# A change to a kernel

A Trainium2 kernel in raw Bass. Each change is traced through the code before it is run; then its result is given, and at the end why.

## The inputs

From the reference program:

~~~python
D_MODEL = 1024
BATCH = 1
SEQ = 256
DEPTH = 2
MLSTM_INNER = 2 * D_MODEL
MLSTM_HEADS = 4
MLSTM_HEAD_DIM = MLSTM_INNER // MLSTM_HEADS
MLSTM_CONV = 4
QKV_BLOCK = 4
MLSTM_CHUNK = 128
S5_GROUP = 16
S5_GROUPS = D_MODEL // S5_GROUP
S5_STATE = 64
S5_CHUNK = 128
DT_MIN = 0.001
DT_MAX = 0.1
D_FF = 2816
N_EXPERTS = 8
TOP_K = 2
N_EVEN = (DEPTH + 1) // 2
N_ODD = DEPTH // 2
DEEPNORM_ALPHA = (2 * DEPTH) ** 0.25
DEEPNORM_BETA = (8 * DEPTH) ** -0.25
LN_EPS = 1e-5
GRID_W = 64
CTX_LEN = 256
N_MIXERS = 3
EPS = 1e-6
ROPE_BASE = 10000.0
Q_BLOCK = 128
N_MOD = 6
MLA_HEADS = 8
MLA_NOPE = 128
MLA_ROPE = 64
MLA_V = 128
MLA_Q_RANK = 384
MLA_KV_RANK = 256
HG_HEADS = 8
HG_DK = D_MODEL // HG_HEADS
HG_DV = D_MODEL // HG_HEADS
HG_CHUNK = 64
DF_HEADS = 8
DF_DQK = D_MODEL // (2 * DF_HEADS)
DF_DV = 2 * DF_DQK
D_FF_2 = -(-(8 * D_MODEL) // (3 * 256)) * 256
N_MLA = (DEPTH + N_MIXERS - 1) // N_MIXERS
N_HG = (DEPTH + N_MIXERS - 2) // N_MIXERS
N_DF = DEPTH // N_MIXERS
def setup_inputs(seed=0):
    out = dict(first_inputs(seed))
    for name, value in second_inputs(seed + 1).items():
        if name != "x":
            out[name + "_2"] = value
    return out
def setup_inputs(seed=0):
    import zlib
    import numpy as np
    out = dict(_drawn_inputs(seed))
    spreads = {}
    factors = {'ada_b': 3.279,
     'ln_mix_g': 2.729,
     'ln_mix_b': 2.83,
     'ln_ffn_g': 2.924,
     'ln_ffn_b': 2.824,
     'mlstm_conv_b': 6.962,
     'mlstm_norm_w': 8.0,
     'mlstm_skip': 8.0,
     's5_lambda_re': 64.0,
     's5_lambda_im': 40.512,
     's5_b_re': 64.0,
     's5_b_im': 64.0,
     's5_c_re': 46.016,
     's5_c_im': 64.0,
     's5_log_dt': 55.424,
     's5_b_glu': 6.132,
     'norm1_w_2': 7.053,
     'norm2_w_2': 6.452,
     'mla_q_norm_w_2': 8.0,
     'mla_kv_norm_w_2': 8.0,
     'mla_qn_w_2': 8.0,
     'mla_qr_w_2': 8.0,
     'mla_kn_w_2': 8.0,
     'mla_kr_w_2': 8.0,
     'hg_o_norm_w_2': 27.082}
    for name, (base, spread) in spreads.items():
        noise = np.random.default_rng([zlib.crc32(name.encode()), seed]).standard_normal(out[name].shape)
        drawn = base * np.exp(spread * noise) if base else spread * noise
        out[name] = jnp.asarray(drawn.astype(out[name].dtype))
    for name, factor in factors.items():
        out[name] = (out[name] * factor).astype(out[name].dtype)
    return out
~~~

## The kernel

This version passes the check below. Parts that the changes do not touch are left out, as marked.

~~~python
from contextlib import ExitStack
import numpy as np
import concourse.bass as bass
from concourse import mybir
P = 128
F32 = mybir.dt.float32
ALU = mybir.AluOpType
ACT = mybir.ActivationFunctionType
AX = mybir.AxisListType
D = 1024
T = 256
DC = D // P
# ... lines 13 to 18 left out
DH = DI // NH
# ... lines 20 to 22 left out
FC = FF // P
FSTEPS = FC // 2
NE = 8
SLOTS = P
PAIR_STEPS = 2 * FSTEPS
# ... lines 28 to 30 left out
AH = 8
NOPE, ROPE = 128, 64
QR, KVR = 384, 256
ATT_SCALE = (NOPE + ROPE) ** -0.5
RING = 6
# ... lines 36 to 42 stand in the diff
    parts = {}
    def put(name, a):
        full = np.zeros((P, a.shape[1]), np.float32)
        full[: a.shape[0]] = a
        parts[name] = full
    put("ident", np.eye(P))
    put("ones", np.ones((P, P)))
    put("block4", (p[:, None] // 4 == np.arange(32)[None]).astype(np.float32))
    s = p[:, None, None] + P * np.arange(2)[None, :, None]
    put("causal", np.where(s <= np.arange(T)[None, None], 0.0, -1e30).reshape(P, 2 * T))
    put("partial", (p[:, None] % 32 == np.arange(2)[None]).astype(np.float32))
# ... lines 54 to 56 left out
    put("before", np.tile((np.arange(NE)[None] < np.arange(NE)[:, None]).reshape(1, -1), (P, 1)))
    rows = T // 64
    row = np.repeat(np.arange(rows, dtype=np.float32), 64)
    col = np.tile(np.arange(64, dtype=np.float32), rows)
    inv = np.power(np.float32(10000.0), -np.arange(0, 32, 2, dtype=np.float32) / np.float32(32)).astype(np.float32)
    ar, ac = row[:, None] * inv, col[:, None] * inv
    ang = np.concatenate([ar, ar, ac, ac], axis=-1).astype(np.float32)
    put("rope_cos", np.cos(ang).T)
    put("rope_sin", np.sin(ang).T)
    rot = np.zeros((ROPE, ROPE), np.float32)
    for i in range(16):
        rot[i, 16 + i] = -1
        rot[16 + i, i] = 1
# ... lines 70 to 80 stand in the diff
    where, at = {}, 0
    for name, a in parts.items():
        where[name] = (at, at + a.shape[1])
        at += a.shape[1]
    return np.concatenate(list(parts.values()), 1).astype(np.float32), where
# ... lines 86 to 104 left out
def mla_sequence():
    seq, waiting = [], []
    for m, (kind, h, n) in enumerate(MLA_ITEMS):
        seq += [("P", m, c) for c in range(n)]
        if waiting:
            seq.append(("S", waiting.pop(), 0))
        waiting.append(m)
        if kind == "kr":
            seq.append(("S", waiting.pop(), 0))
        if kind == "kn" and h % 4 == 3:
            seq += [("V", h // 4, a) for a in range(4)]
    seq.append(("S", waiting.pop(), 0))
# ... lines 117 to 129 left out
TILES = [("ada_a", 12), ("m_in", 16), ("ada_b", 36), ("m_out", 8), ("ffn0", 3 * FSTEPS), ("ada_c", 48), ("glu", 8),
         ("moe", 3 * FSTEPS * NE), ("mla_in", 3), ("mla_uq", 3), ("mla_ukv", 2), ("mla_o", 4),
         ("ffn2", 34), ("hg_z", 8), ("hg_q", 4), ("hg_i", 4), ("hg_g", 4), ("hg_o", 4),
         ("ffn3", 3 * FSTEPS)]
JOBS = [("params", 5), ("xT", 4), ("m_fold", 4), ("m_in", 16), ("m_qk", 16), ("m_fsel", 1),
        ("m_v", 8), ("m_cT", 1), ("m_rows", NH), ("m_head", 4 * NH),
        ("m_out", 4), ("ln0", 3), ("ffn0", 2 * FSTEPS), ("ln1", 3), ("s_bT", 4), ("s_cT", 4),
        ("s_pair", NPAIR), ("glu", 8), ("ln2", 3), ("router", 1), ("u_tok", 4), ("gateT", 1),
# ... lines 138 to 145 stand in the diff
    tile_of, job_of = reserve(TILES), reserve(JOBS)
    with ExitStack() as ctx:
        signals = {}
        def S(name):
            if name not in signals:
                signals[name] = ctx.enter_context(nc.semaphore(name))
            return signals[name]
        def sb(name, shape, scope=ctx):
            return scope.enter_context(nc.sbuf_tensor(name, shape, F32))
# ... lines 155 to 158 left out
        psum = ctx.enter_context(nc.psum_tensor("psum", [P, 8, BANK], F32))
        ring = sb("ring", [P, RING, SLOT])
        cst = sb("cst", [P, const.shape[1] - 2 * P])
# ... lines 162 to 167 left out
        small = sb("small", [P, 64])
        stat = sb("stat", [P, 2, T])
        zeros = sb("zeros", [P, P])
        router_w = sb("router_w", [P, DC, NE])
        one = sb("one", [P, 3])
        ln_eps, rms_eps = one[:, 1:2], one[:, 2:3]
        inverse_std = small[:, 8:12]
        ln_affine = small[:, 24:56].rearrange("p (i c) -> p i c", c=DC)
        def c_(name):
            a, b = cols[name]
            return cst[:, a:b]
        ident, ones = c_("ident"), c_("ones")
        def c_one(n):
            return ones[:, 0:1].broadcast_to([P, n])
# ... lines 182 to 185 left out
        def wait_free(pe, j, it=None, per=0):
            if it is not None or j // NB > 0:
                pe.wait_ge(bank_out[j % NB], val(j // NB, it, per // NB))
        def wait_full(eng, j, it=None, per=0):
            eng.wait_ge(bank_full[j % NB], val(j // NB + 1, it, per // NB))
        def full(ins, j):
            ins.then_inc(bank_full[j % NB], 1)
        def out_of(ins, j):
            ins.then_inc(bank_out[j % NB], 1)
        def wait_out(eng, j, it=None, per=0):
            eng.wait_ge(bank_out[j % NB], val(j // NB + 1, it, per // NB))
        def bank(j):
            return psum[:, j % NB, :]
# ... lines 199 to 254 left out
        act_in = sb("act_in", [P, DC, T])
# ... lines 256 to 327 left out
        T2 = 2 * T
        a2 = sb("a2", [P, DC, T2], second)
        ctxT = sb("ctxT", [P, DC, T], second)
# ... lines 331 to 361 left out
        hid2 = sb("hid2", [P, FC, T2], work)
        sil2 = sb("sil2", [P, 2, T2], work)
# ... lines 364 to 366 left out
        lf = sb("lf", [P, 2, AH, T2], work)
        kf = sb("kf", [P, 2, AH, T2], work)
        itok = sb("itok", [P, 4, D], work)
        ework2 = sb("ework2", [P, 2, AH, T], work)
        lbs = sb("lbs", [P, 3, 16], work)
# ... lines 372 to 387 stand in the diff
        def hi_half(x, b):
            return x.rearrange("p h (n t) -> p h n t", t=2 * b)[:, :, :, b:2 * b]
        out_tok = ework2.rearrange("p k h t -> p (k h t)")[:, 0:2 * D].rearrange("p (a d) -> p a d", a=2)
        block = ctx.enter_context(nc.Block())
        @block.sync
        def _(sp):
            def load(t, width, shape, src, it=None, per=0):
                if it is not None or t >= RING:
                    sp.wait_ge(tile_begun, val(t - RING + 2, it, per))
                dst = ring[:, t % RING, 0:width]
                for pattern, dims in shape:
                    dst = dst.rearrange(pattern, **dims)
                sp.dma_start(dst, src).then_inc(loaded[t % RING], 16)
# ... lines 401 to 428 left out
            def stage_prep():
                sp.dma_start(cst[:], const[:, 0:cst.shape[1]]).then_inc(S("params_in"), 16)
                sp.wait_ge(S("prow_zero"), 1)
                for dst, src in prow_dmas:
                    sp.dma_start(dst, src).then_inc(S("params_in"), 16)
# ... lines 434 to 492 left out
                t0 = tile_of["ffn2"]
# ... lines 494 to 504 left out
                    load_cols(tile_of["hg_z"] + i, mat, D + 256 * i, 256)
                for i in range(4):
                    load_cols(tile_of["hg_q"] + i, mat, 256 * i, 256)
                for i in range(4):
                    load_cols(tile_of["hg_i"] + i, mat, 3 * D + 256 * i, 256)
                for i in range(4):
                    load_cols(tile_of["hg_g"] + i, mat, 4 * D + 256 * i, 256)
                for i in range(4):
                    load_cols(tile_of["hg_o"] + i, w["hg_w_o_2"][0], 256 * i, 256)
# ... lines 514 to 534 left out
        def _(pe):
            def mm_pair(t, j, src, kc=DC, start=True, stop_=True, it=None, per_t=0, per_j=0, width=256, before=None):
                wait_tile(pe, t, it, per_t)
                wait_free(pe, j, it, per_j)
                tile = ring[:, t % RING, :]
                for n in range(2):
                    for k in range(kc):
                        if before is not None and n == 0:
                            before(k)
                        last = pe.matmul(bank(j)[:, n * T:(n + 1) * T],
                                         tile[:, k * width + n * P:k * width + (n + 1) * P], src(k),
                                         start=start and k == 0, stop=stop_ and k == kc - 1)
                        if n == 0 and k == 0:
                            last.then_inc(tile_begun, 1)
                full(last, j)
# ... lines 550 to 561 left out
            def ada_columns(stage, s, n):
                pe.wait_ge(S("mod_rows_out"), ADA_STAGES[stage][0] + s + 1)
                swapped = (tile_of[f"ada_{stage}"] + 2 * s) % RING == RING - 1
                for m in range(4):
                    at = (4 * s + (m + 2 * swapped) % 4) * n + (24 if stage == "b" else 0)
# ... lines 567 to 623 left out
            def ffn(name, steps, ready):
# ... lines 625 to 628 left out
                def down(t, i, it, last_step=False):
                    wait_tile(pe, t, it, 6)
                    wait_out(pe, j0 + 2 * i + 1, it, 4)
                    for n in range(DC):
                        for k in range(2):
                            last = pe.matmul(psum[:, NB + n // 2, (n % 2) * T:(n % 2 + 1) * T],
                                             ring[:, t % RING, k * D + n * P:k * D + (n + 1) * P],
                                             hid[:, i % 2, k], start=False, stop=last_step and k == 1,
                                             skip_group_check=True)
# ... lines 638 to 672 left out
            def stage_mlstm():
# ... lines 674 to 737 left out
                for h in range(NH):
# ... lines 739 to 751 left out
                    for g in range(2):
                        wait_free(pe, j + 2 + g)
                        for e in range(2):
                            for s in range(2):
                                at = h * DH + (2 * g + e) * P
# ... lines 757 to 764 left out
                for half in range(2):
                    pe.wait_ge(S("h_out_ready"), 2 * half + 2)
# ... lines 767 to 784 left out
            def stage_ffn0():
                ffn("ffn0", FSTEPS, lambda k: pe.wait_ge(S("ffn0_in_ready"), k + 1))
# ... lines 787 to 947 left out
            def mm_wide(j, t, col0, rows, src, kc, width, first, before=None):
                wait_free(pe, j)
                for k in range(kc):
                    if before is not None:
                        before(k)
                    at = k * width + col0
# ... lines 954 to 957 left out
            def rms2(i, src, n=4, between=None):
# ... lines 959 to 972 left out
            def stage_mla():
                rms2(0, rms_sq)
                for key in MLA_SEQ:
# ... lines 976 to 986 left out
                    name, h, n, rows, dst, weight, slots = item_of(m)
# ... lines 988 to 1019 left out
                pe.wait_ge(S("rope_ready"), AH + 1)
# ... lines 1021 to 1043 left out
                wait_out(pe, attn_job["O", AH - 1, 0])
# ... lines 1045 to 1049 left out
            def stage_ffn2():
                rms2(1, rms_sq2)
                t0, j0 = tile_of["ffn2"], job_of["ffn2"]
# ... lines 1053 to 1068 left out
                for i in range(12):
                    t, k0 = t0 + 22 + i, 4 * (i % 6)
                    wait_tile(pe, t)
                    if i == 0:
                        wait_out(pe, j0 + 4 * FSTEPS - 1)
# ... lines 1074 to 1084 left out
            def stage_hg():
                rms2(2, rms_sq_hg)
                for i in range(16):
                    t = tile_of["hg_z"] + i // 2
                    if i % 2 == 0:
                        wait_tile(pe, t)
                    mm_wide(job_of["hg_z"] + i, t, P * (i % 2), P, lambda k: a2[:, k], DC, 256, i % 2 == 0,
# ... lines 1092 to 1098 stand in the diff
                    wait_free(pe, j)
                    for a in range(2):
                        tok = (2 * (i % 2) + a) * P
                        for k in range(DC):
                            last = pe.matmul(bank(j)[:, a * T:(a + 1) * T], a2[:, k, tok:tok + P],
                                             ring[:, t % RING, k * 256:(k + 1) * 256], start=k == 0, stop=k == DC - 1)
# ... lines 1105 to 1178 stand in the diff
            def stage_out():
                for g in range(4):
                    c0, a = 4 * (g // 2), g % 2
                    pe.wait_ge(S("x_final"), 4 + c0)
# ... lines 1183 to 1195 left out
        def _(act):
            def root(j, dst, src, n, eps):
                wait_full(act, j)
                out_of(act.activation(dst, src, ACT.Sqrt, bias=eps[0:dst.shape[0]], scale=1.0 / n), j)
# ... lines 1200 to 1205 left out
            def mod_rows_out(stage, s):
                act.wait_ge(tile_begun, tile_of[f"ada_{stage}"] + 2 * s + 2)
                act.activation(mod_rows, psum[:, 6, :], ACT.Copy).then_inc(S("mod_rows_out"), 1)
# ... lines 1209 to 1229 left out
            def stage_mlstm():
# ... lines 1231 to 1256 left out
                act.activation(gate_rows[0:NH, 2], gate_rows[0:NH, 2], ACT.Ln, bias=one[0:NH, 0:1]).then_inc(S("ln_f_ready"), 1)
# ... lines 1258 to 1264 left out
                act.activation(gate_rows[0:NH, 6], gate_rows[0:NH, 6], ACT.Exp, scale=-1.0).then_inc(S("gate_rows_ready"), 1)
                for h in range(NH):
                    for s in range(2):
                        act.wait_ge(S("decay_sum_ready"), 2 * h + s + 1)
                        act.activation(decay[:, s], decay[:, s], ACT.Exp, bias=cT[:, s, h:h + 1]).then_inc(S("decay_ready"), 1)
# ... lines 1270 to 1285 left out
            def s5_exponentials():
                act.wait_ge(S("s5_in"), 9 * 16)
                act.activation(sv[:, 0], sv[:, 0], ACT.Exp).then_inc(S("dt_ready"), 1)
# ... lines 1289 to 1325 left out
            def stage_moe():
                act.wait_ge(S("logits_ready"), 1)
                act.activation(lg[:, 1], lg[:, 1], ACT.Exp).then_inc(S("exp_logits_ready"), 1)
# ... lines 1329 to 1342 left out
                def experts(gathered):
                    n_cols = SLOTS if gathered else T
                    def outputs(e, it):
                        act.wait_ge(S("hidden_free"), val(2 + FSTEPS * (e + 1), it, PAIR_STEPS))
                        act.activation(ye[:, 0:BANK], psum[:, NB, :], ACT.Copy)
                        act.activation(ye[:, BANK:D], psum[:, NB + 1, :], ACT.Copy).then_inc(S("ye_ready"), 1)
# ... lines 1349 to 1369 left out
            def rms2(i, dst, ready, halves_in, n=4):
# ... lines 1371 to 1382 left out
            def stage_mla():
                rms2(0, rms_sq, lambda c: act.wait_ge(S("x2_ready"), c // 2 + 1), (0,))
# ... lines 1385 to 1392 left out
                for kind, m, c in MLA_SEQ:
# ... lines 1394 to 1397 left out
                    elif kind == "P":
                        name, h, n, rows, dst, weight, slots = item_of(m)
# ... lines 1400 to 1403 left out
                        at = c if n > 1 else h
# ... lines 1405 to 1429 left out
            def stage_ffn2():
                rms2(1, rms_sq2, lambda c: wait_out(act, job_of["mla_o"] + c), (0, 1))
# ... lines 1432 to 1442 left out
                whole = (FSTEPS - 3) // 3
# ... lines 1444 to 1446 left out
                for i in range(3 + 3 * whole, FSTEPS):
                    body(None, i)
            def stage_hg():
                rms2(2, rms_sq_hg, lambda c: act.wait_ge(S("x_mid_ready"), c + 1), (0, 1))
# ... lines 1451 to 1498 stand in the diff
            def stage_out():
                for g in range(4):
                    j = job_of["outT"] + g
                    wait_full(act, j)
                    out_of(act.activation(out_tok[:, g % 2, (g // 2) * BANK:(g // 2 + 1) * BANK], bank(j), ACT.Copy), j)
# ... lines 1504 to 1515 left out
        def _(dve):
# ... lines 1517 to 1539 left out
            def layer_norm(i, l, which, signal):
# ... lines 1541 to 1548 left out
                dve.reciprocal(inverse_std[:, 0:2], inverse_std[:, 0:2]).then_inc(S("ln_inverse_ready"), 1)
# ... lines 1550 to 1594 left out
            def stage_prep():
# ... lines 1596 to 1614 left out
                mask = c_("block4")[:, :, None].broadcast_to([P, 32, 4])
# ... lines 1616 to 1739 left out
            def s5_parameters():
                dt, th, lam, mag, kk, sn, hs, den, ar, ai, kr, ki, cs, t1 = (sv[:, i] for i in range(14))
# ... lines 1742 to 1762 left out
                dve.tensor_scalar(hs, sn, 0.5, None, ALU.mult).then_inc(S("theta_ready"), 1)
# ... lines 1764 to 1788 left out
            def stage_s5():
# ... lines 1790 to 1801 left out
                def pair(c, i):
# ... lines 1803 to 1805 left out
                    dve.wait_ge(bank_full[j % NB], c + (j // NB + 1))
# ... lines 1807 to 1855 left out
            def stage_moe():
# ... lines 1857 to 1867 left out
                before = c_("before").rearrange("p (e j) -> p e j", e=NE)[:, None].broadcast_to([P, 2, NE, NE])
# ... lines 1869 to 1910 left out
                def experts(gathered):
# ... lines 1912 to 1945 left out
                    else:
                        dve.wait_ge(S("hidden_free"), 2 + FSTEPS * NE)
# ... lines 1948 to 1955 left out
            def rms2(i, m, norm, shift, dst):
# ... lines 1957 to 1960 left out
                dve.reciprocal(inverse_std[:, 0:n], inverse_std[:, 0:n]).then_inc(S("rms_inverse_ready"), 1)
# ... lines 1962 to 1974 left out
            def stage_mla():
                rms2(0, 2, "norm1_w_20", 0, [a2[:, :, 0:T], a2[:, :, T:T2]])
                for kind, m, c in MLA_SEQ:
                    if kind != "S":
                        continue
                    name, h, n, rows, dst, weight, slots = item_of(m)
# ... lines 1981 to 1983 left out
                    dve.reciprocal(st, st).then_inc(S("nrstd_ready"), 1)
# ... lines 1985 to 2025 left out
            def stage_ffn2():
                rms2(1, 2, "norm2_w_20", 24, [a2[:, :, 0:T], a2[:, :, T:T2]])
                j0 = job_of["ffn2"]
                def body(it, i):
                    for n in range(2):
# ... lines 2031 to 2033 left out
                        at = val(2 * i + n, it, 6)
# ... lines 2035 to 2043 left out
            def stage_hg():
                rms2(2, 3, "norm1_w_21", 0, [a2[:, :, 0:T], a2[:, :, T:T2]])
                dve.tensor_tensor(lbs[:, 0], col("lb", 16, 16), col("lb", 0, 16), ALU.subtract
# ... lines 2047 to 2050 left out
                for d in range(2):
                    for h in range(AH):
                        i = d * AH + h
                        wait_out(dve, job_of["hg_z"] + i)
# ... lines 2055 to 2133 stand in the diff
                    for n in range(2):
                        c = 2 * i + n
                        last = dve.scalar_tensor_tensor(xT[:, c], bank(j)[:, n * T:(n + 1) * T], mod[:, 3, 16 + c, 0:1],
                                                        xT[:, c], ALU.mult, ALU.add)
                    out_of(last, j)
            def stage_ffn3():
                rms2(3, 3, "norm2_w_21", 24, [act_in[:]])
                hidden_steps("ffn3", FSTEPS)
# ... lines 2142 to 2157 left out
        def _(pool):
# ... lines 2159 to 2213 left out
            def turn_back(c, i):
                p = 4 * c + i
                z, x, tmp = (halves_of(a) for a in (zris[i % 2], xris[i % 2], xtmp))
# ... lines 2217 to 2224 left out
                pool.tensor_tensor(x[:, 1], x[:, 1], tmp[:, 1], ALU.add).then_inc(S("s5_x_ready"), 1)
# ... lines 2226 to 2230 left out
            for kind, m, c in MLA_SEQ:
                if kind == "S":
                    name, h, n, rows, dst, weight, slots = item_of(m)
                    st = nstat[0:rows, m % 2]
                    pool.wait_ge(S("nrstd_ready"), m + 1)
                    for k in range(n):
                        d = dst[0:rows, k if n > 1 else h]
                        pool.tensor_tensor(d, d, st, ALU.mult)
                    pool.drain()
                    for k in range(n):
# ... lines 2241 to 2261 stand in the diff
    nc = bacc.Bacc("TRN2", target_bir_lowering=False, num_devices=1)
    arrays, w = {}, {}
    for name, a in inputs.items():
        if name.startswith("df_"):
            continue
        a = np.ascontiguousarray(a)
        arrays[f"in_{name}"] = a
        w[name] = nc.dram_tensor(f"in_{name}", a.shape, mybir.dt.from_np(a.dtype), kind="ExternalInput").ap()
    table, _ = shape_constants()
    arrays["shape_constants"] = table
    const = nc.dram_tensor("shape_constants", table.shape, F32, kind="ExternalInput").ap()
# ... lines 2273 to 2276 left out
~~~

## The check

Each version is built for the chip and then run in the instruction-level simulator with its race detector on. The run must end, and the outputs must be finite and agree with the reference within bounds. A version can fail by a data race, a semaphore race, a deadlock, NaN or inf, wrong values, a read of memory that it has not written, or a refusal by the build. The simulator fills memory that was never written with NaN and refuses most reads of bytes that still belong to an earlier tile.

## Change 1, to the kernel above

~~~diff
--- before.py
+++ after.py
@@ -36,7 +36,7 @@
 SLOT = 2048
 NB = 4
 BANK = 512
-LEVELS = [64, 32, 16, 8, 4, 2, 1]
+LEVELS = [1, 2, 4, 8, 16, 32, 64]
 ADA_STAGES = {"a": (0, 6), "b": (6, 18), "c": (24, 24)}
 def shape_constants():
     p = np.arange(P)
@@ -70,11 +70,10 @@
         rot[32 + i, 48 + i] = -1
         rot[48 + i, 32 + i] = 1
     put("rotT", rot.T)
-    masks = []
+    masks = [np.eye(P, dtype=bool)]
     for b in LEVELS:
         same = p[:, None] // (2 * b) == p[None] // (2 * b)
         masks.append(same & (p[:, None] // b != p[None] // b))
-    masks.append(np.eye(P, dtype=bool))
     put("levels", np.concatenate(masks, 1).astype(np.float32))
     put("earlier", (p[:, None] < p[None]).astype(np.float32))
     put("slots", np.tile(p[None], (P, 1)))
@@ -138,8 +137,8 @@
         ("places", 1), ("gates", 4), ("scatterT", 4), ("gather", 16),
         ("moe", 2 * FSTEPS * NE), ("ctxT", 4), ("ln3", 3), ("rms0", 2),
         ("mla_seq", len(MLA_SEQ)), ("rope", AH + 1), ("attn", len(ATTN_SEQ)), ("mla_o", 8), ("rms1", 2),
-        ("ffn2", 4 * FSTEPS), ("rms2", 2), ("hg_z", 16), ("hg_q", 4), ("hg_i", 8), ("hg_g", 4),
-        ("hg_wk", 8), ("hg_state", 4), ("hg_level", 4 * (len(LEVELS) + 2)), ("hg_norm", 4), ("hg_o", 4), ("rms3", 2),
+        ("ffn2", 4 * FSTEPS), ("rms2", 2), ("hg_z", 16), ("hg_q", 4), ("hg_i", 8), ("hg_g0", 1),
+        ("hg_g1", 1), ("hg_wk", 8), ("hg_g2", 1), ("hg_state", 4), ("hg_g3", 1), ("hg_sums", 1), ("hg_spread", 4), ("hg_o", 4), ("rms3", 2),
         ("ffn3", 2 * FSTEPS), ("outT", 4)]
 def build_program(nc, w, const, out):
     _, cols = shape_constants()
@@ -372,16 +371,24 @@
         work.close()
         rms_sq_hg = itok.rearrange("p a d -> p (a d)").rearrange("p (c t) -> p c t", t=T2)
         ework = a2.rearrange("p c t -> p (c t)").rearrange("p (k h t) -> p k h t", k=2, h=AH)
-        eworks = (ework, ework2)
-        wkT = ework2.rearrange("p k h t -> p (k h t)").rearrange("p (i s) -> p i s", s=P)
-        qh = act_in
-        gsil = ctxT
-        atts = [lf[:, b // 2, 4 * (b % 2):4 * (b % 2) + 4, T:T + P] for b in range(4)]
-        hstat = itok[:, 0:2].rearrange("p a d -> p (a d)").rearrange("p (h t) -> p h t", h=AH)
+        qb, qf = ework2[:, 0], ework2[:, 1]
+        ek = ctxT
+        qh, gsil = act_in, act_in
+        inverse_o = small[:, 8:24]
         state = kf
+        N_LEV = len(LEVELS) + 2
+        def span(tensor, offset, dims):
+            return bass.AP(tensor, offset, [[tensor.shape[1] * tensor.shape[2] * tensor.shape[3], P]] + dims)
+        def queries(h, a, b):
+            at = h * T + a * P
+            return span(ework2, at, [[2 * b, P // (2 * b)], [AH * T + b, 2], [1, b]])
+        def att_blocks(g, cross):
+            s, t = (1, 0) if cross else (0, 0)
+            at = s * AH * T2 + 2 * g * T2 + T + t
+            return span(lf, at, [[T2, 2], [(-1 if cross else 1) * AH * T2 + P, 2], [1, P]])
         rms_sq3 = kf[:, 0].rearrange("p h t -> p (h t)")[:, 0:DC * T].rearrange("p (c t) -> p c t", t=T)
-        hid3 = gsil[:, 0:4].rearrange("p (b a) t -> p b a t", a=2)
-        sil3 = gsil[:, 4:8].rearrange("p (b a) t -> p b a t", a=2)
+        hid3 = ctxT[:, 0:4].rearrange("p (b a) t -> p b a t", a=2)
+        sil3 = ctxT[:, 4:8].rearrange("p (b a) t -> p b a t", a=2)
         ffn_bufs["ffn3"] = (hid3, sil3)
         def lo_half(x, b):
             return x.rearrange("p h (n t) -> p h n t", t=2 * b)[:, :, :, 0:b]
@@ -1092,7 +1099,7 @@
                             both_ready(2) if i == 0 else None)
                 for i in range(4):
                     mm_pair(tile_of["hg_q"] + i, job_of["hg_q"] + i, lambda k: a2[:, k, 0:T])
-                for i in range(8):
+                def values(i):
                     t, j = tile_of["hg_i"] + i // 2, job_of["hg_i"] + i
                     if i % 2 == 0:
                         wait_tile(pe, t)
@@ -1105,74 +1112,85 @@
                             if i % 2 == 0 and a == 0 and k == 0:
                                 last.then_inc(tile_begun, 1)
                     full(last, j)
-                for i in range(4):
-                    mm_pair(tile_of["hg_g"] + i, job_of["hg_g"] + i, lambda k: a2[:, k, 0:T])
+                def gates(i):
+                    mm_pair(tile_of["hg_g"] + i, job_of[f"hg_g{i}"], lambda k: a2[:, k, 0:T])
+                def level(lev):
+                    pe.wait_ge(S("ek_ready"), lev + 1)
+                    if lev == 0:
+                        wait_out(pe, job_of["hg_q"] + 3)
+                    else:
+                        pe.wait_ge(S("qf_ready"), lev)
+                        pe.wait_ge(S("qb_ready"), lev)
+                        pe.wait_ge(S("att_out"), 4 * lev)
+                    for g in range(4):
+                        for i in range(4):
+                            h, a = 2 * g + i // 2, i % 2
+                            if lev == 0:
+                                s, eq = a, qh[:, h, a * P:(a + 1) * P]
+                            elif lev == N_LEV - 1:
+                                s, eq = 1 - a, (qb, qf)[a][:, h, a * P:(a + 1) * P]
+                            else:
+                                s, eq = a, queries(h, a, LEVELS[lev - 1])
+                            last = pe.matmul(psum[:, NB + g, i * P:(i + 1) * P], ek[:, h, s * P:(s + 1) * P], eq,
+                                             start=True, stop=True)
+                        last.then_inc(S("att_full"), 1)
                 for i in range(8):
-                    if i % 4 == 0:
-                        pe.wait_ge(S("ctx_keys_ready"), i // 4 + 1)
+                    values(i)
+                    level(i)
+                gates(0)
+                level(8)
+                gates(1)
+                pe.wait_ge(S("ctx_keys_ready"), 2)
+                for i in range(8):
                     turn(job_of["hg_wk"] + i, [kf[:, i // 4, 2 * (i % 4) + h, T + a * P:T + (a + 1) * P]
                                                for h in range(2) for a in range(2)])
+                gates(2)
                 wait_out(pe, job_of["hg_wk"] + 7)
+                wait_out(pe, job_of["hg_i"] + 7)
                 for i in range(4):
                     j = job_of["hg_state"] + i
                     wait_free(pe, j)
                     for n in range(4):
                         m = 4 * i + n
                         for a in range(2):
-                            last = pe.matmul(bank(j)[:, n * P:(n + 1) * P], wkT[:, 2 * m + a],
+                            last = pe.matmul(bank(j)[:, n * P:(n + 1) * P], kf[:, m // AH, m % AH, a * P:(a + 1) * P],
                                              itok[:, 2 + a, (m % AH) * P:(m % AH + 1) * P], start=a == 0, stop=a == 1)
                     full(last, j)
-                for b in range(4):
-                    pe.matmul(psum[:, NB + b, :], zeros[:], cst[:, 0:BANK], start=True, stop=False, skip_group_check=True)
-                pe.wait_ge(S("q_decayed"), 1)
+                gates(3)
+                pe.wait_ge(S("att_out"), 4 * N_LEV)
+                pe.wait_ge(S("qf_ready"), N_LEV)
+                pe.wait_ge(S("qb_ready"), N_LEV)
                 wait_out(pe, job_of["hg_state"] + 3)
-                def o_at(h, a=0, n=T):
-                    return psum[:, NB + h // 2, (h % 2) * T + a:(h % 2) * T + a + n]
                 for h in range(AH):
+                    o = psum[:, NB + h // 2, (h % 2) * T:(h % 2 + 1) * T]
+                    for s in range(2):
+                        pe.matmul(o, itok[:, s, h * P:(h + 1) * P], lf[:, s, h, T:T2], start=h % 2 == 0 and s == 0,
+                                  stop=False, skip_group_check=True)
                     for d in range(2):
-                        last = pe.matmul(o_at(h), state[:, d, h, T:T + P], ework[:, d, h], start=False, stop=False,
+                        last = pe.matmul(o, state[:, d, h, T:T + P], (qf, qb)[d][:, h], start=False, stop=d == 1,
                                          skip_group_check=True)
-                last.then_inc(S("q_decayed_used"), 1)
-                def read_out(n):
-                    lev, g = n // 4, n % 4
-                    j = job_of["hg_level"] + n
-                    wait_out(pe, j)
-                    for i in range(4):
-                        h, a = 2 * g + i // 2, i % 2
-                        s = 1 - a if lev == 0 else a
-                        last = pe.matmul(o_at(h, a * P, P), itok[:, s, h * P:(h + 1) * P], atts[n % 4][:, i],
-                                         start=False, stop=lev == n_lev - 1, skip_group_check=True)
-                    last.then_inc(S("att_used"), 1)
-                n_lev = len(LEVELS) + 2
-                for lev in range(n_lev):
-                    pe.wait_ge(S("level_ready"), lev + 1)
-                    for g in range(4):
-                        n = 4 * lev + g
-                        j = job_of["hg_level"] + n
-                        wait_free(pe, j)
-                        for i in range(4):
-                            h, a = 2 * g + i // 2, i % 2
-                            s = 1 - a if lev == 0 else a
-                            eq = qh if lev == n_lev - 1 else eworks[lev % 2][:, 0]
-                            ek = eworks[lev % 2][:, 1]
-                            last = pe.matmul(bank(j)[:, i * P:(i + 1) * P], ek[:, h, s * P:(s + 1) * P],
-                                             eq[:, h, a * P:(a + 1) * P], start=True, stop=True)
-                        full(last, j)
-                    if lev >= 1:
-                        for g in range(4):
-                            read_out(4 * (lev - 1) + g)
-                for g in range(4):
-                    read_out(4 * (n_lev - 1) + g)
+                    if h % 2:
+                        last.then_inc(S("o_full"), 1)
+                j = job_of["hg_sums"]
+                wait_free(pe, j)
+                for h in range(AH):
+                    if h % 2 == 0:
+                        pe.wait_ge(S("o_sq_ready"), h // 2 + 1)
+                    for a in range(2):
+                        last = pe.matmul(bank(j)[:, 2 * h + a:2 * h + a + 1], ework[:, 0, h, a * P:(a + 1) * P], ones[:, 0:1],
+                                         start=True, stop=True)
+                full(last, j)
+                pe.wait_ge(S("o_inverse_ready"), 1)
                 for i in range(4):
-                    j = job_of["hg_norm"] + i
-                    pe.wait_ge(S("o_sq_ready"), i + 1)
+                    j = job_of["hg_spread"] + i
                     wait_free(pe, j)
-                    for h in range(2):
-                        last = pe.matmul(bank(j)[:, h * T:(h + 1) * T], ones, ework[:, 0, 2 * i + h], start=True, stop=True)
+                    for n in range(4):
+                        last = pe.matmul(bank(j)[:, n * P:(n + 1) * P],
+                                         inverse_o[:, 4 * i + n:4 * i + n + 1].broadcast_to([P, P]), ident, start=True, stop=True)
                     full(last, j)
-                pe.wait_ge(S("hg_o_ready"), 1)
                 for i in range(4):
-                    mm_pair(tile_of["hg_o"] + i, job_of["hg_o"] + i, lambda k: ework[:, 1, k])
+                    mm_pair(tile_of["hg_o"] + i, job_of["hg_o"] + i, lambda k: ework[:, 1, k],
+                            before=(lambda k: pe.wait_ge(S("hg_o_ready"), k // 2 + 1)) if i == 0 else None)
             def stage_ffn3():
                 rms2(3, rms_sq3, 2, clear_sums)
                 ffn("ffn3", FSTEPS, lambda k: pe.wait_ge(S("a2_lat_ready"), 24 + k + 1))
@@ -1451,48 +1469,51 @@
                 rms2_ctx(2, 3, 0)
                 act.wait_ge(S("lb_logits_ready"), 1)
                 act.activation(lbs[:, 0], lbs[:, 0], ACT.Sigmoid).then_inc(S("lb_ready"), 1)
-                def log_forget(d):
-                    act.wait_ge(S("forget_ready"), d + 1)
-                    act.activation(lf[:, d], lf[:, d], ACT.Ln).then_inc(S("log_forget_ready"), 1)
                 for i in range(16):
                     j = job_of["hg_z"] + i
                     d, h = i // AH, i % AH
                     wait_full(act, j)
                     act.activation(lf[:, d, h], bank(j), ACT.Sigmoid)
                     out_of(act.activation(kf[:, d, h], bank(j), ACT.Sigmoid, scale=-1.0), j)
-                    if i == AH + 3:
-                        log_forget(0)
                 for i in range(4):
                     j = job_of["hg_q"] + i
                     wait_full(act, j)
                     out_of(act.activation(qh[:, 2 * i:2 * i + 2], bank(j).rearrange("p (a t) -> p a t", a=2), ACT.Copy), j)
-                log_forget(1)
-                for i in range(8):
+                def values(i):
                     j = job_of["hg_i"] + i
                     wait_full(act, j)
                     a = 2 * (i % 2)
                     out_of(act.activation(itok[:, a:a + 2, 256 * (i // 2):256 * (i // 2 + 1)],
                                           bank(j).rearrange("p (a t) -> p a t", a=2), ACT.Copy), j)
-                for d in range(2):
-                    act.wait_ge(S("ctx_decay_ready"), d + 1)
-                    act.activation(lf[:, d, :, T:T2], lf[:, d, :, T:T2], ACT.Exp).then_inc(S("ctx_decay_exp"), 1)
-                for i in range(4):
-                    j = job_of["hg_g"] + i
+                def gates(i):
+                    j = job_of[f"hg_g{i}"]
                     wait_full(act, j)
                     out_of(act.activation(gsil[:, 2 * i:2 * i + 2], bank(j).rearrange("p (a t) -> p a t", a=2), ACT.Silu), j)
-                act.wait_ge(S("lat_sums_ready"), 1)
-                act.activation(ework[:], lf[:, :, :, 0:T], ACT.Exp).then_inc(S("q_decay_exp"), 1)
-                for lev in range(len(LEVELS) + 1):
-                    act.wait_ge(S("level_exponents"), lev + 1)
-                    e = eworks[lev % 2]
-                    act.activation(e[:], e[:], ACT.Exp).then_inc(S("level_exp"), 1)
+                def keys(lev):
+                    b = LEVELS[lev - 1] if lev < N_LEV - 1 else P
+                    act.wait_ge(S("att_full"), 4 * lev)
+                    if lev >= 2:
+                        act.wait_ge(S("kf_ready"), lev - 1)
+                        act.wait_ge(S("kb_ready"), lev - 1)
+                    act.activation(lo_half(ek, b), lo_half(kf[:, 0, :, 0:T], b), ACT.Copy)
+                    act.activation(hi_half(ek, b), hi_half(kf[:, 1, :, 0:T], b), ACT.Copy).then_inc(S("ek_ready"), 1)
+                for i in range(8):
+                    values(i)
+                    keys(i + 1)
+                for i in range(2):
+                    gates(i)
+                for i in range(8):
+                    j = job_of["hg_wk"] + i
+                    wait_full(act, j)
+                    out_of(act.activation(kf[:, i // 4, 2 * (i % 4):2 * (i % 4) + 2, 0:T],
+                                          bank(j).rearrange("p (h t) -> p h t", h=2), ACT.Copy), j)
+                for i in range(2, 4):
+                    gates(i)
                 for i in range(4):
-                    act.wait_ge(S("att_used"), 4 * (len(LEVELS) + 2))
+                    act.wait_ge(S("o_full"), i + 1)
                     act.activation(ework[:, 0, 2 * i:2 * i + 2], psum[:, NB + i].rearrange("p (h t) -> p h t", h=2), ACT.Square
                                    ).then_inc(S("o_sq_ready"), 1)
-                for i in range(4):
-                    j = job_of["hg_norm"] + i
-                    root(j, hstat[:, 2 * i:2 * i + 2].rearrange("p h t -> p (h t)"), bank(j), P, rms_eps)
+                root(job_of["hg_sums"], inverse_o, bank(job_of["hg_sums"])[:, 0:2 * AH], P, rms_eps)
             def stage_ffn3():
                 rms2(3, rms_sq3, lambda c: wait_out(act, job_of["hg_o"] + c // 2), (0,), 2)
                 silu_steps("ffn3", FSTEPS)
@@ -2055,79 +2076,61 @@
                         lb, lb1 = lbs[:, 0, i:i + 1], lbs[:, 1, i:i + 1]
                         dve.tensor_scalar(lf[:, d, h], lf[:, d, h], lb1, lb, ALU.mult, ALU.add)
                         dve.tensor_scalar(kf[:, d, h], kf[:, d, h], lb1, None, ALU.mult)
+                    dve.drain().then_inc(S("forget_ready"), 1)
+                    for h in range(AH):
+                        x = lf[:, d, h, T:T2] if d else lf[:, d, h, T2 - 1:T - 1:-1]
+                        dve.tensor_tensor_scan(x, x, zeros[:, 0:1].broadcast_to([P, T]), 1.0, ALU.mult, ALU.add)
                     dve.drain()
-                    dve.tensor_scalar(lf[:, d], lf[:, d], 2.0 ** -64, None, ALU.max).then_inc(S("forget_ready"), 1)
-                for d in range(2):
-                    dve.wait_ge(S("log_forget_ready"), d + 1)
-                    tmp = ework2[:, d]
-                    for h in range(AH):
-                        src = lf[:, d, h, T:T2] if d else lf[:, d, h, T2 - 1:T - 1:-1]
-                        dst = tmp[:, h] if d else tmp[:, h, ::-1]
-                        dve.tensor_tensor_scan(dst, c_one(T), src, 0.0, ALU.mult, ALU.add)
-                    dve.drain()
-                    dve.tensor_tensor(lf[:, d, :, T:T2], tmp, lf[:, d, :, T:T2], ALU.subtract).then_inc(S("ctx_decay_ready"), 1)
-                for d in range(2):
-                    for h in range(AH):
-                        x = lf[:, d, h, T - 1::-1] if d else lf[:, d, h, 0:T]
-                        last = dve.tensor_tensor_scan(x, c_one(T), x, 0.0, ALU.mult, ALU.add)
-                dve.drain().then_inc(S("lat_sums_ready"), 1)
-                for d in range(2):
-                    dve.wait_ge(S("ctx_decay_exp"), d + 1)
-                    dve.tensor_tensor(kf[:, d, :, T:T2], kf[:, d, :, T:T2], lf[:, d, :, T:T2], ALU.mult
-                                      ).then_inc(S("ctx_keys_ready"), 1)
-                for i in range(8):
-                    j = job_of["hg_wk"] + i
-                    wait_full(dve, j)
-                    out_of(dve.tensor_copy(wkT[:, 4 * i:4 * i + 4], bank(j).rearrange("p (i s) -> p i s", s=P)), j)
+                    key, past = ((T + 1, T2), (T, T2 - 1)) if d else ((T, T2 - 1), (T + 1, T2))
+                    dve.tensor_tensor(kf[:, d, :, key[0]:key[1]], kf[:, d, :, key[0]:key[1]], lf[:, d, :, past[0]:past[1]],
+                                      ALU.mult).then_inc(S("ctx_keys_ready"), 1)
+                f, k = lf[:, 0, :, 0:T], kf[:, 0, :, 0:T]
+                dve.tensor_tensor(ek[:], k, kf[:, 1, :, 0:T], ALU.add).then_inc(S("ek_ready"), 1)
+                wait_out(dve, job_of["hg_q"] + 3)
+                dve.tensor_tensor(qf, qh[:], f, ALU.mult).then_inc(S("qf_ready"), 1)
+                def att_out(lev):
+                    for g in range(4):
+                        dve.wait_ge(S("att_full"), 4 * lev + g + 1)
+                        src = psum[:, NB + g].rearrange("p (h a t) -> p h a t", h=2, a=2)
+                        dst = att_blocks(g, lev == N_LEV - 1)
+                        if lev == N_LEV - 1:
+                            ins = dve.tensor_copy(dst, src)
+                        else:
+                            mask = c_("levels")[:, lev * P:(lev + 1) * P].bitcast(mybir.dt.int32)
+                            ins = dve.copy_predicated(dst, mask[:, None, None, :].broadcast_to([P, 2, 2, P]), src)
+                        ins.then_inc(S("att_out"), 1)
+                att_out(0)
+                for lev in range(1, N_LEV):
+                    b = LEVELS[lev - 1] if lev < N_LEV - 1 else P
+                    shape = [P, AH, T // (2 * b), b]
+                    f_lo, f_hi = lo_half(f, b)[:, :, :, 0:1], hi_half(f, b)[:, :, :, 0:1]
+                    if lev < N_LEV - 1:
+                        dve.wait_ge(S("ek_ready"), lev + 1)
+                        dve.tensor_tensor(lo_half(k, b), lo_half(k, b), f_hi.broadcast_to(shape), ALU.mult
+                                          ).then_inc(S("kf_ready"), 1)
+                    dve.wait_ge(S("att_full"), 4 * lev + 4)
+                    dve.tensor_tensor(hi_half(qf, b), hi_half(qf, b), f_lo.broadcast_to(shape), ALU.mult
+                                      ).then_inc(S("qf_ready"), 1)
+                    if lev < N_LEV - 1:
+                        dve.tensor_tensor(f_lo, f_lo, f_hi, ALU.mult)
+                    att_out(lev)
                 for i in range(4):
                     j = job_of["hg_state"] + i
                     wait_full(dve, j)
                     m = 4 * i
                     out_of(dve.tensor_copy(state[:, m // AH, m % AH:m % AH + 4, T:T + P],
                                            bank(j).rearrange("p (i s) -> p i s", s=P)), j)
-                dve.wait_ge(S("q_decay_exp"), 1)
-                for d in range(2):
-                    last = dve.tensor_tensor(ework[:, d], ework[:, d], qh[:], ALU.mult)
-                last.then_inc(S("q_decayed"), 1)
-                def att_out(n):
-                    lev, j = n // 4, job_of["hg_level"] + n
-                    if n >= 4:
-                        dve.wait_ge(S("att_used"), n - 3)
+                wait_out(dve, job_of["hg_sums"])
+                dve.reciprocal(inverse_o, inverse_o).then_inc(S("o_inverse_ready"), 1)
+                for i in range(4):
+                    j = job_of["hg_spread"] + i
                     wait_full(dve, j)
-                    src = bank(j).rearrange("p (i t) -> p i t", t=P)
-                    if lev == 0:
-                        ins = dve.tensor_copy(atts[n % 4], src)
-                    else:
-                        mask = c_("levels")[:, (lev - 1) * P:lev * P]
-                        ins = dve.tensor_tensor(atts[n % 4], src, mask[:, None, :].broadcast_to([P, 4, P]), ALU.mult)
-                    out_of(ins, j)
-                for lev, b in enumerate([P] + LEVELS):
-                    e = eworks[lev % 2]
-                    dve.wait_ge(S("level_exp"), lev + 1)
-                    dve.tensor_tensor(e[:, 0], e[:, 0], qh[:], ALU.mult)
-                    for half, part in ((0, lo_half), (1, hi_half)):
-                        dve.tensor_tensor(part(e[:, 1], b), part(e[:, 1], b), part(kf[:, half, :, 0:T], b), ALU.mult)
-                    dve.drain().then_inc(S("level_ready"), 1)
-                    if lev >= 1:
-                        for i in range(4):
-                            att_out(4 * (lev - 1) + i)
-                lev = len(LEVELS) + 1
-                wait_full(dve, job_of["hg_level"] + 4 * (lev - 2) + 3)
-                dve.tensor_tensor(eworks[lev % 2][:, 1], kf[:, 0, :, 0:T], kf[:, 1, :, 0:T], ALU.add
-                                  ).then_inc(S("level_ready"), 1)
-                for n in range(4 * (lev - 1), 4 * (lev + 1)):
-                    att_out(n)
-                for i in range(4):
-                    wait_out(dve, job_of["hg_norm"] + i)
-                    hs = hstat[:, 2 * i:2 * i + 2]
+                    wait_out(dve, job_of["hg_g3"])
                     o = ework[:, 1, 2 * i:2 * i + 2]
-                    dve.reciprocal(hs, hs)
+                    out_of(dve.tensor_tensor(o, gsil[:, 2 * i:2 * i + 2], bank(j).rearrange("p (h t) -> p h t", h=2), ALU.mult), j)
                     dve.drain()
                     dve.scalar_tensor_tensor(o, psum[:, NB + i].rearrange("p (h t) -> p h t", h=2), col("hg_o_norm_w_2"),
-                                             hs, ALU.mult, ALU.mult)
-                    dve.drain()
-                    last = dve.tensor_tensor(o, o, gsil[:, 2 * i:2 * i + 2], ALU.mult)
-                last.then_inc(S("hg_o_ready"), 1)
+                                             o, ALU.mult, ALU.mult).then_inc(S("hg_o_ready"), 1)
                 for i in range(4):
                     j = job_of["hg_o"] + i
                     wait_full(dve, j)
@@ -2241,21 +2244,26 @@
                         d = dst[0:rows, k if n > 1 else h]
                         last = pool.tensor_scalar(d, d, col(weight, k)[0:rows], None, ALU.mult)
                     last.then_inc(S("item_normed"), 1)
-            for lev, b in enumerate([P] + LEVELS):
-                e = eworks[lev % 2]
-                if lev == 0:
-                    pool.wait_ge(S("q_decayed_used"), 1)
-                if lev >= 2:
-                    wait_full(pool, job_of["hg_level"] + 4 * (lev - 2) + 3)
-                f, g = lf[:, 0, :, 0:T], lf[:, 1, :, 0:T]
+            f, k = lf[:, 1, :, 0:T], kf[:, 1, :, 0:T]
+            pool.wait_ge(S("forget_ready"), 2)
+            wait_out(pool, job_of["hg_q"] + 3)
+            pool.tensor_tensor(qb, qh[:], f, ALU.mult).then_inc(S("qb_ready"), 1)
+            for lev in range(1, N_LEV):
+                b = LEVELS[lev - 1] if lev < N_LEV - 1 else P
                 shape = [P, AH, T // (2 * b), b]
-                f_ref = lo_half(f, b)[:, :, :, b - 1:b].broadcast_to(shape)
-                g_ref = hi_half(g, b)[:, :, :, 0:1].broadcast_to(shape)
-                pool.tensor_tensor(hi_half(e[:, 0], b), hi_half(f, b), f_ref, ALU.subtract)
-                pool.tensor_tensor(lo_half(e[:, 0], b), lo_half(g, b), g_ref, ALU.subtract)
-                pool.tensor_tensor(lo_half(e[:, 1], b), f_ref, lo_half(f, b), ALU.subtract)
-                pool.tensor_tensor(hi_half(e[:, 1], b), g_ref, hi_half(g, b), ALU.subtract)
-                pool.drain().then_inc(S("level_exponents"), 1)
+                f_lo, f_hi = lo_half(f, b)[:, :, :, 0:1], hi_half(f, b)[:, :, :, 0:1]
+                if lev < N_LEV - 1:
+                    pool.wait_ge(S("ek_ready"), lev + 1)
+                    pool.drain()
+                    pool.tensor_tensor(hi_half(k, b), hi_half(k, b), f_lo.broadcast_to(shape), ALU.mult
+                                       ).then_inc(S("kb_ready"), 1)
+                pool.wait_ge(S("att_full"), 4 * lev + 4)
+                pool.drain()
+                pool.tensor_tensor(lo_half(qb, b), lo_half(qb, b), f_hi.broadcast_to(shape), ALU.mult
+                                   ).then_inc(S("qb_ready"), 1)
+                if lev < N_LEV - 1:
+                    pool.drain()
+                    pool.tensor_tensor(f_lo, f_lo, f_hi, ALU.mult)
 def kernel(**inputs):
     import concourse.bacc as bacc
     from concourse.bass_utils import run_bass_kernel_spmd
~~~

### Trace

1. The hunks, in order.
 - `LEVELS` is reversed; the identity mask moves to the front of "levels".
 - `JOBS`: "hg_g" splits into four single jobs; "hg_level" and "hg_norm" go; "hg_sums" 1 and "hg_spread" 4 arrive.
 - Aliases: `qb, qf` are planes of `ework2`, `ek` is `ctxT`, `gsil` and `qh` share `act_in`, `inverse_o` is `small[:, 8:24]`, and `span` builds raw patterns.
 - PE: `values(i)` interleaves with `level(i)` in PSUM banks 4 to 7; then turns, states, outputs, sums and spread.
 - ACT: `keys`, gates, copies of the turned keys into `kf[..., 0:T]`, squares.
 - DVE: products of forget gates replace logs, with predicated copies into `lf[..., T:T2]`.
 - Pool: the backward products on `lf[:, 1]`, `kf[:, 1]` and `qb`.

2. Job order against PE order. PE issues values 0..7, g0, g1, wk 0..7, g2, state 0..3, g3, sums, spread 0..3, hg_o, which is the order in `JOBS`. The four rotating banks therefore see increasing jobs. With g3 = X, X reuses state 0's bank, sums state 1's, and spread+2 g3's. ACT consumes values, g0, g1, wk, g2, g3, sums; DVE consumes state, spread, hg_o. Each `wait_free` has its `out_of`.

3. Can the level loop block? `N_LEV` is 9. DVE raises `ek_ready` to 1 and ACT runs `keys(1)`..`keys(8)`, reaching 9; `level(8)` wants 9. `keys(8)` wants `att_full` 32 and `kf_ready`, `kb_ready` 7; levels 1..7 give seven each. `level(1)` wants `qf_ready` 1, `qb_ready` 1, `att_out` 4; the last wants 8, 8, 32. The final outputs want `qf_ready` 9 (1 + 8) and `att_out` 36. On ACT, `keys(8)` stands before `gates(0)`, and PE's `gates(0)` needs from ACT only an older value bank freed. No cycle appears.

4. Does `ek` get overwritten under a reader? `keys(1)` waits `att_full` 4, so level 0 has read it; `keys(lev)` waits 4*lev. `ek_ready` has two incrementers, but ACT's first follows `att_full`, which follows PE's wait on DVE's increment. The semaphore has one order.

5. Is `qh` lost to the gates? `gates(0)` writes `act_in` after `keys(8)`, which saw `att_full` 32. Level 7 waited on `qf_ready` and `qb_ready` 7, so both initial products have read `qh`; level 0's matmuls are long done. Closed.

6. Indices. `queries` has element n at 2bn in plane 0 (`qb`) for the low half and at 2bn + b in plane 1 (`qf`) for the high half; the plane step 8*256 + b stays inside the 4096-element row. At b = 1 the high query carries q·f and the low key k, which is the decay from neighbour to neighbour. Then high `qf` gains the low block's product, low `k` the high block's, and `f_lo` becomes the block product. At b = 64 the first dimension has count 1. Level 8 uses `(qb, qf)[a]` against key block 1 - a, and `qf` then spans all 256 steps for the state term.

7. `att_blocks`: diagonal blocks start at plane 0 column T and step 8*512 + 128 to plane 1; cross blocks start at plane 1 and step -4096 + 128. Plane is the key block and column block the query, as the final matmul reads `lf[:, s, h, T:T2]`. Identity plus seven masks cover every pair in a 128 block once, so the old scan values there are all replaced. The mask is fp32 1.0 viewed as int32, nonzero. The data comes from PSUM and the mask from SBUF, so there is only one PSUM tensor input.

8. Context keys: d = 0 multiplies keys T..T2-2 by the suffix product at T+1..T2-1; d = 1 takes the prefix at s - 1. These are the old exclusive sums as products. No log remains, and a product reaching 0 is finite.

9. Turned keys go to `kf[..., 0:T]` after ACT's `keys(8)`; the last `k` products were awaited there (7 and 7). State matmuls wait hg_wk+7 and hg_i+7. State is copied into `kf[..., T:T+P]` after all turns fed those matmuls. Closed.

10. PSUM 4 to 7: `level(lev)` waits `att_out` 4*lev. The output's first matmul per bank has `start` for even h only; it clears the bank's bits, and the odd head's first matmul overwrites, as the Trainium skill's PSUM page states. `o_full` fires after the odd head, and ACT squares a finished bank into `a2`, whose last readers, g3's matmuls, came earlier on PE.

11. Norm: sums columns 2h + a, root into 16 columns, reciprocal, then the spread puts inverse n on every partition through `ident`. 4i + n gives head 2i + n//2, block n%2, matching the multiply. The wait on g3's out covers `gsil`; a drain separates the two writes of `o`; `hg_o_ready` k//2 + 1 runs 1 to 4. `inverse_o` overlaps `inverse_std`, whose next use follows hg_o. Other users of columns 12 to 23 would be in left-out lines.

12. DVE hazards. Does the product `f_lo` of step lev reach step lev+1? The update has no increment and no drain. Next step's `k` product reads it as `f_hi` after `ek_ready` lev+2, which depends on `att_full` 4(lev+1), issued before that update. Thus no semaphore covers this read. Four predicated copies of DVE stand between. The Trainium skill's VectorE page measures stale reads only between consecutive operations and says one intervening DVE op removes them. The `qf` product and the next update are covered besides, by `att_full` of a level that waited on `att_out`. Whether the detector wants more than intervening operations is not shown; Pool does drain at this place.

13. Pool: each read of a product follows a drain; `forget_ready` 2 comes from a drain after both directions' scaling. `qb` is rewritten only after `att_full` 4*lev + 4.

14. Weighing. Counts, bank order, aliases and masks all close. The riskiest access is DVE's read of `f_hi` after the previous step's `f_lo` update, held by four intervening DVE operations rather than a semaphore; next come the raw patterns and the predicated copy, which show no broken rule. The forecast is a pass, with a data race on that product as the main alternative.

Verdict before the run: it passes the check (chance of passing: 66 in 100).

### Result

The version failed with a data race.

~~~text
RaceCondition: Single-core race (core 0)
READ(lf) without proper synchronization with prior op WRITE(lf) which is DVE instruction #1143, but this READ is only synchronized with DVE instructions through #1141.
Prior Instruction I-11983 : DVE TensorTensor out=[dt.float32@lf_set:[[8192, 128], [512, 8], [2, 128]]] in=[dt.float32@lf_set:[[8192, 128], [512, 8], [2, 128]], dt.float32@lf_set+1:[[8192, 128], [512, 8], [2, 128]]] op=AluOpType.mult 
Current Instruction I-11993 : DVE TensorTensor wait:S[ek_ready]>=3 out=[dt.float32@kf_set:[[8192, 128], [512, 8], [4, 64], [1, 2]]] in=[dt.float32@kf_set:[[8192, 128], [512, 8], [4, 64], [1, 2]], dt.float32@lf_set+2:[[8192, 128], [512, 8], [4, 64], [0, 2]]] op=AluOpType.mult  update:S[kf_ready]++1
~~~

## Trying a fix

Step 12 found it. I-11993 is level 2's `k` product, waiting on `ek_ready` 3; #1143 is level 1's `f_lo` update on `lf`. That wait reaches DVE only through #1141. The update needs a `dve.drain()` behind it, which orders every later read.

~~~diff
--- before.py
+++ after.py
@@ -2114,4 +2114,5 @@
                     if lev < N_LEV - 1:
                         dve.tensor_tensor(f_lo, f_lo, f_hi, ALU.mult)
+                        dve.drain()
                     att_out(lev)
                 for i in range(4):
~~~

The drain follows each of the seven `f_lo` updates, so the next level's `k` product reads a finished product. It raises no semaphore and waits on no other engine, so every count stays and no cycle can form. The `qf` products and predicated copies were already ordered through `att_full`. What is left is a second fault that the race hid: a value error in the raw patterns, the predicated copy or the columns of `small`. Chance of passing: 82 in 100.

The patched version failed with a data race.

~~~text
RaceCondition: Single-core race (core 0)
WRITE(lf) without proper synchronization with prior op READ(lf) which is DVE instruction #1149, but this WRITE is only synchronized with DVE instructions through #1147.
Prior Instruction I-11996 : DVE TensorTensor wait:S[att_full]>=12 out=[dt.float32@ework2_set+2050:[[4096, 128], [4, 512], [1, 2]]] in=[dt.float32@ework2_set+2050:[[4096, 128], [4, 512], [1, 2]], dt.float32@lf_set:[[8192, 128], [512, 8], [4, 64], [0, 2]]] op=AluOpType.mult  update:S[qf_ready]++1
Current Instruction I-11997 : DVE TensorTensor out=[dt.float32@lf_set:[[8192, 128], [512, 8], [4, 64]]] in=[dt.float32@lf_set:[[8192, 128], [512, 8], [4, 64]], dt.float32@lf_set+2:[[8192, 128], [512, 8], [4, 64]]] op=AluOpType.mult 
~~~

### A second try, on top of the first

The first try's cause was right, and its race is gone; the patch fell short, and a second race shows that the first one hid. Prior instruction I-11996, #1149, is level 2's `qf` product, waiting on `att_full` 12 and reading `f_lo` with step 0 over two elements. Current instruction I-11997 is that level's update, writing the same `f_lo`. Level 2's matmuls waited on `att_out` 8, so that wait covers DVE through level 1's last copy, #1147. The `k` product #1148 and the `qf` product #1149 follow, and nothing orders the update after them. The change's undrained update line set it off. A repair needs a drain before the update too, as Pool has between its `qb` product and its own update. The drain behind the update stays for the next `k` product.

~~~diff
--- before.py
+++ after.py
@@ -2113,4 +2113,5 @@
                                       ).then_inc(S("qf_ready"), 1)
                     if lev < N_LEV - 1:
+                        dve.drain()
                         dve.tensor_tensor(f_lo, f_lo, f_hi, ALU.mult)
                         dve.drain()
~~~

Each update now stands between two drains: its write follows the `qf` product's broadcast read, and the next `k` product follows its write. Neither drain carries a semaphore, so counts and engine order stay as they were. DVE's other reads and overwrites in the level loop go through `att_full`, `ek_ready` or `att_out`. The two races came one after another, so a third in a later part, or a value error in the raw patterns, is the remaining risk. Chance of passing: 80 in 100.

The patched version passed the check.

The run confirms that drains on both sides of the update satisfy the race detector and that the values agree; it was not on a chip. It does not prove the second drain alone, since the first stood with it. The patch orders both reported pairs with real drains, before and after each of the seven updates. The first try said that the `qf` products were already ordered through `att_full`. That holds for the values they read, but not for the update's write after their read. The first forecast named value errors as what was left, but a second race on the same update was.

## Why change 1 failed

In both reported pairs the detector wanted the later DVE access ordered by a semaphore or a drain after the earlier conflicting one; queue order alone did not count. The second run shows this for a write after a broadcast read. Level 1's update, #1143, also overwrites what its `qf` product has just read, but there b is 1 and both walk the same elements in the same order; no run reported that pair. Before the change, `level_exponents` came from drains, as did `level_ready` on all but the last level, and the level loop wrote `lf` only through `atts`, in columns from T on, not in the columns 0 to T - 1 that it read.

On the chip the VectorE page disagrees for the read: in its measured cases one intervening DVE op removes the stale read, and four stood here. This exact form was not run.

On a chip. Only the checker objects to this; by the code and the pages no harm to the result on a chip follows (not run).

The trace in hindsight. Step 12 went wrong. It reached the first pair and wrote "Thus no semaphore covers this read", then set against that only the VectorE page's measurement about an intervening op. That is evidence about silicon; the check is a race detector, and step 12 itself left open whether the detector wants more.

The printed code pointed the other way. Pool puts `pool.drain()` before both products that read the updated block product and before the update itself, and DVE uses `dve.drain()` between the dependent writes of `o`.

Step 12 also called the next update "covered besides". That holds for the values which the update reads, but not for its write: the `qf` product of the same level reads `f_lo` just before, and `att_full` is older than that read. The second run failed there, and the patched version passes with a drain on each side. Step 14 named a data race on this product as the main alternative but ranked it below a pass; its "held by four intervening DVE operations rather than a semaphore" does not hold for this check.

To carry over. When one engine updates a buffer in place and reads it back on the next loop trip, trace each awaited semaphore to an increment on the update or on a later compute instruction of that engine, or find a drain; intervening ops on that engine did not satisfy this race detector. Do the same for the update's write against the broadcast read just before it.
